# A change to a kernel

A Trainium2 kernel in raw Bass. Each change is traced through the code before it is run; then its result is given, and at the end why.

## The inputs

From the reference program:

~~~python
D_MODEL = 2048
BATCH = 1
SEQ = 256
DEPTH = 2
N_MIXERS = 4
DEEPNORM_ALPHA = (2.0 * DEPTH) ** 0.25
DEEPNORM_BETA = (8.0 * DEPTH) ** -0.25
LN_EPS = 1e-5
D_FF = 4 * D_MODEL
NEG_INF = -1e30
LRU_WIDTH = D_MODEL
LRU_BLOCKS = 8
LRU_BLOCK_W = LRU_WIDTH // LRU_BLOCKS
CONV_WIDTH = 4
LRU_C = 8.0
ATTN_HEAD_DIM = 128
ATTN_HEADS = D_MODEL // ATTN_HEAD_DIM
MOBA_BLOCK = 256
MOBA_TOPK = 3
MOBA_Q_CHUNK = 16
ROPE_THETA = 500000.0
ROPE_DIM = ATTN_HEAD_DIM // 4
RWKV_HEAD_DIM = 64
RWKV_HEADS = D_MODEL // RWKV_HEAD_DIM
RWKV_DECAY_LORA = 96
RWKV_AAA_LORA = 96
RWKV_GATE_LORA = 256
RWKV_LNX_EPS = 64e-5
POOL_WINDOWS = (2, 4, 8, 16)
POOL_GROUPS = len(POOL_WINDOWS)
POOL_GROUP_W = D_MODEL // POOL_GROUPS
kernel_name = "hybrid_rglru_moba_rwkv7_pool_deepnorm"
~~~

The reference program's inputs, by name, type and shape:

~~~text
x: float32 [1, 256, 2048]
ln_g: float32 [2, 2, 2048]
ln_b: float32 [2, 2, 2048]
mlp_w1: float32 [2, 2048, 8192]
mlp_w2: float32 [2, 8192, 2048]
rg_w_in: float32 [1, 2048, 4096]
rg_conv_w: float32 [1, 4, 2048]
rg_conv_b: float32 [1, 2048]
rg_gate_a_w: float32 [1, 8, 256, 256]
rg_gate_a_b: float32 [1, 8, 256]
rg_gate_x_w: float32 [1, 8, 256, 256]
rg_gate_x_b: float32 [1, 8, 256]
rg_lambda: float32 [1, 2048]
rg_w_out: float32 [1, 2048, 2048]
moba_w_qkv: float32 [1, 2048, 6144]
moba_w_out: float32 [1, 2048, 2048]
rwkv_mu: float32 [0, 6, 2048]
rwkv_w_rkv: float32 [0, 3, 2048, 2048]
rwkv_w0: float32 [0, 2048]
rwkv_w_w1: float32 [0, 2048, 96]
rwkv_w_w2: float32 [0, 96, 2048]
rwkv_a0: float32 [0, 2048]
rwkv_a_w1: float32 [0, 2048, 96]
rwkv_a_w2: float32 [0, 96, 2048]
rwkv_g_w1: float32 [0, 2048, 256]
rwkv_g_w2: float32 [0, 256, 2048]
rwkv_k_k: float32 [0, 2048]
rwkv_k_a: float32 [0, 2048]
rwkv_r_k: float32 [0, 32, 64]
rwkv_lnx_g: float32 [0, 2048]
rwkv_lnx_b: float32 [0, 2048]
rwkv_w_out: float32 [0, 2048, 2048]
pool_w: float32 [0, 4, 512, 512]
pool_scale: float32 [0, 2048]
~~~

## The kernel

This version passes the check below. Parts that the changes do not touch are left out, as marked.

~~~python
from contextlib import ExitStack
import numpy as np
import concourse.bass as bass
from concourse import mybir
F32 = mybir.dt.float32
F32R = mybir.dt.float32r
ALU = mybir.AluOpType
ACT = mybir.ActivationFunctionType
AX_X = mybir.AxisListType.X
P = 128
T = 256
D = 2048
NC = D // P
HALVES = T // P
GROUP = 4
NG = NC // GROUP
COLS = GROUP * P
KCH = 2
BLOCKS = NC // KCH
BLK = KCH * COLS
SPLITS = 4
AHEAD = 4
D_FF = 8192
SLABS = D_FF // D
LRU_BLOCKS = 8
LRU_W = D // LRU_BLOCKS
CONV = 4
LRU_C = 8.0
ROPE_HALF = 16
DEPTH = 2
ALPHA = (2.0 * DEPTH) ** 0.25
LN_EPS = 1e-5
QK_SCALE = 128 ** -0.5
NEG = -1e30
B_U = 0
B_GATES = B_U + NG * BLOCKS
B_G = B_GATES + BLOCKS
B_RO = B_G + NG * BLOCKS
B_MLP0 = B_RO + NG * BLOCKS
B_QKV = B_MLP0 + 2 * SLABS * NG * BLOCKS
B_MO = B_QKV + 3 * NG * BLOCKS
B_MLP1 = B_MO + NG * BLOCKS
B_END = B_MLP1 + 2 * SLABS * NG * BLOCKS
SLAB_BLOCKS = 2 * NG * BLOCKS
T_U, T_G, T_RO, T_MLP0, T_MO, T_MLP1 = 0, 4, 8, 12, 44, 48
R_X, R_CONV, R_RO, R_LN0, R_SQ0, R_LN1, R_ATT, R_LN2, R_SQ1 = 0, 8, 16, 24, 32, 64, 72, 80, 88
AHEAD_X = 2
LATE = AHEAD + BLOCKS - 1
START = AHEAD + 2
NEXT = LATE + 3
STEPS = NC // 2
HELD = BLOCKS - SPLITS
Z_DVE = 2 + NG
C_LNG, C_LNB, C_CONVW, C_CONVB, C_BA, C_BX, C_LAM = 0, 64, 128, 192, 208, 224, 240
def build_trunk(nc, x, ln_g, ln_b, mlp_w1, mlp_w2, rg_w_in, rg_conv_w, rg_conv_b, rg_gate_a_w,
                rg_gate_a_b, rg_gate_x_w, rg_gate_x_b, rg_lambda, rg_w_out, moba_w_qkv, moba_w_out,
                rope, out):
    with ExitStack() as ctx:
        def sb(name, shape, dt=F32):
            return ctx.enter_context(nc.sbuf_tensor(name, shape, dt))
        def sem(name):
            return ctx.enter_context(nc.semaphore(name))
        xin = sb("xin", [P, NC, 2, T], F32R)
        hid = sb("hid", [P, NC, 2, T], F32R)
# ... lines 65 to 68 left out
        e1 = sb("e1", [P, GROUP, T])
# ... lines 70 to 73 left out
        prm = sb("prm", [P, 256])
# ... lines 75 to 79 left out
        small = sb("small", [P, 8, NC])
        bnst = sb("bnst", [P, HALVES, NG, 6])
        mv = sb("mv", [P, HALVES, 2])
        tok = sb("tok", [P, 3, HALVES])
        stat = sb("stat", [P, 4, 8])
        ps = ctx.enter_context(nc.psum_tensor("ps", [P, 8, 512], F32))
        u3 = f1[:, :].rearrange("p (c t) -> p c t", t=T)
        r3 = f2[:, :].rearrange("p (c t) -> p c t", t=T)
        i3 = f3[:, :].rearrange("p (c t) -> p c t", t=T)
        acc = gate[:, :].rearrange("p (c t) -> p c t", t=T)
# ... lines 90 to 96 left out
        res = f1[:, :].rearrange("p (a n) -> p a n", a=HALVES)
        gain_row, bias_row = gate[:, 0:D], gate[:, D:2 * D]
        norm_t = f3[:, :].rearrange("p (c t) -> p c t", t=T)
        std, rstd, shift = tok[:, 0, :], tok[:, 1, :], tok[:, 2, :]
        stage_full = [sem(f"stage_full{s}") for s in range(BLOCKS)]
        x_loaded = [sem(f"x_loaded{k}") for k in range(BLOCKS)]
        prm_loaded = sem("prm_loaded")
# ... lines 104 to 106 left out
        pair_ready = sem("pair_ready")
        psum_free = sem("psum_free")
        xt_done = sem("xt_done")
# ... lines 110 to 120 left out
        conv_link = sem("conv_link")
        conv_hi = sem("conv_hi")
        sig_done = sem("sig_done")
        ui_sum = sem("ui_sum")
        b_ready = sem("b_ready")
        ui_ready = sem("ui_ready")
        tanh_done = sem("tanh_done")
        rec_root = sem("rec_root")
        rec_link = sem("rec_link")
# ... lines 130 to 142 left out
        ln_var = sem("ln_var")
        ln_root = sem("ln_root")
        ln_inv = sem("ln_inv")
        ln_shift = sem("ln_shift")
        z_dve = sem("z_dve")
        z_act = sem("z_act")
        v_done = sem("v_done")
        x_hi = sem("x_hi")
        qk_link = sem("qk_link")
# ... lines 152 to 166 left out
        def banks(half):
            return ps[:, 4 * half:4 * half + 4, :]
        def xt_bank(k):
            return ps[:, 4 + k % 4, :].rearrange("p (c t) -> p c t", t=T)
        def cols_of(w, first):
            return w.rearrange("(b k p) n -> b p k n", k=KCH, p=P)[:, :, :, bass.ds(first, COLS)]
        block = ctx.enter_context(nc.Block())
        @block.sync
        def _(sp):
            def load_block(src, kb, b):
                if b is not None:
                    sp.wait_ge(wl_done, b - (BLOCKS - 1))
                sp.dma_start(wst[:, kb, :].rearrange("p (k n) -> p k n", k=KCH), src)\
                  .then_inc(stage_full[kb], 16)
            def load_turn(w, col, b):
                col = sp.snap(col)
                src = cols_of(w, col)
                for kb in range(BLOCKS):
                    load_block(src[kb], kb, b + kb)
# ... lines 186 to 219 left out
            def load_rows(n):
                if n == 0:
                    sp.wait_ge(pair_ready, R_RO + BLOCKS)
                else:
                    sp.wait_ge(prepped, NG * (n + 1))
                for dst, src in ((gain_row, ln_g), (bias_row, ln_b)):
                    sp.dma_start(dst, src[n // 2, n % 2:n % 2 + 1, :].to_broadcast([P, D]))\
                      .then_inc(rows_loaded, 16)
# ... lines 228 to 253 left out
            for h in range(HALVES):
                for g in range(NG):
                    sp.wait_ge(out_done, h * NG + g + 1)
                    cols = slice(g * COLS, (g + 1) * COLS)
                    sp.dma_start(out[0, h * P:(h + 1) * P, cols], res[:, h, cols]).then_inc(stored, 16)
            sp.wait_ge(stored, 16 * HALVES * NG)
        @block.gpsimd
        def _(pool):
            pool.memset(ident[:, :], 0.0).then_inc(consts, 1)
            pool.memset(ones[:, :], 1.0 / D).then_inc(consts, 1)
            pool.memset(maskt[:, :], 0.0).then_inc(consts, 1)
            pool.wait_ge(consts, 3)
            pool.affine_select(out=ident[:, :], in_=ident[:, :], compare_op=ALU.not_equal, fill=1.0,
                               base=0, pattern=[[-1, P]], channel_multiplier=1).then_inc(consts, 1)
            for lo, base, n in ((0, 0, P), (P, P, 2 * P)):
                pool.affine_select(out=maskt[:, lo:lo + n], in_=maskt[:, lo:lo + n],
                                   compare_op=ALU.is_ge, fill=NEG, base=base,
                                   pattern=[[-1, n]], channel_multiplier=1).then_inc(consts, 1)
            pool.wait_ge(sig_done, 4)
            for g in range(NG):
                rows = slice(g * GROUP, (g + 1) * GROUP)
                if g >= 1:
                    pool.wait_ge(ui_ready, g)
                pool.tensor_tensor(e1[:, :, :], hid[:, rows, 0, :], hid[:, rows, 1, :], ALU.add)\
                    .then_inc(ui_sum, 1)
                pool.wait_ge(ui_sum, g + 1)
                pool.tensor_tensor(i3[:, rows, :], i3[:, rows, :], e1[:, :, :], ALU.mult)\
                    .then_inc(ui_ready, 1)
            for g in range(NG):
                rows = slice(g * GROUP, (g + 1) * GROUP)
                pool.wait_ge(rec_link, g + 1)
                pool.wait_ge(ui_ready, g + 1)
                pool.tensor_tensor(i3[:, rows, :], i3[:, rows, :], r3[:, rows, :], ALU.mult)\
                    .then_inc(b_ready, 1)
        @block.tensor
        def _(pe):
            def turn(src, half, b, ready, between={}):
                dst = banks(half)
                for kb in range(BLOCKS):
                    if kb in between:
                        between[kb]()
                    pe.wait_ge(pair_ready, ready + (kb + 1))
                    pe.wait_ge(wl_done, b + kb + 1)
                    for c in range(kb * KCH, (kb + 1) * KCH):
                        s = c // KCH % SPLITS
                        for n in range(GROUP):
                            w = slice(c % KCH * COLS + n * P, c % KCH * COLS + (n + 1) * P)
                            pe.matmul(dst[:, n, :], wh[:, s, w], src[:, c, :, :], start=(c == 0), stop=False)
                            mm = pe.matmul(dst[:, n, 0:T], wl[:, s, w], src[:, c, 0, :],
                                           start=False, stop=(c == NC - 1))
                    mm.then_inc(mm_done, 1)
            def token_step(half, a, c, part, low):
                s = c // KCH % SPLITS
                w = slice(c % KCH * COLS, (c % KCH + 1) * COLS)
                return pe.matmul(banks(half)[:, a, :], hid[:, c, part, a * P:(a + 1) * P],
                                 (wl if low else wh)[:, s, w], start=(c == 0 and part + low == 0),
                                 stop=(c == NC - 1 and low == 1))
            def token_turn(half, b, ready):
                for kb in range(BLOCKS):
                    pe.wait_ge(pair_ready, ready + (kb + 1))
                    pe.wait_ge(wl_done, b + kb + 1)
                    for c in range(kb * KCH, (kb + 1) * KCH):
                        for part, low in ((0, 0), (1, 0), (0, 1)):
                            for a in range(HALVES):
                                mm = token_step(half, a, c, part, low)
                    mm.then_inc(mm_done, 1)
# ... lines 320 to 340 left out
            def pair(src, b, ready, free):
                for j in range(2):
                    pe.wait_ge(psum_free, free + (j - 1))
                    turn(src, j, b + j * BLOCKS, ready)
            def input_pair(k):
                pe.wait_ge(x_loaded[k], 16)
                if k >= 4:
                    pe.wait_ge(pair_ready, R_X + k - 3)
                for q in range(KCH):
                    for h in range(HALVES):
                        c = k * KCH + q
                        mm = pe.transpose(xt_bank(k)[:, q, h * P:(h + 1) * P],
                                          f1[:, h * D + c * P:h * D + (c + 1) * P], ident[:, :])
                mm.then_inc(xt_done, 1)
            def parameters():
                pe.wait_ge(prm_loaded, 16 * 8)
                pe.wait_ge(pair_ready, R_X + 5)
                for k in range(2):
                    mm = pe.transpose(ps[:, 4, k * P:(k + 1) * P], f2[:, k * P:(k + 1) * P], ident[:, :])
                mm.then_inc(prm_t, 1)
            def keep_warm(times, warm_bank=3):
                for _ in range(times):
                    pe.matmul(ps[:, warm_bank, 0:P], ones[:, :], ones[:, :], start=True, stop=True)
# ... lines 364 to 373 left out
            for gt in range(4):
# ... lines 375 to 379 left out
                for half in range(2):
# ... lines 381 to 396 left out
                    mm.then_inc(mm_done, 1)
            pe.wait_ge(sig_done, 3)
            with pe.Fori(0, NG // 2) as h:
                for j in range(2):
                    if j == 1:
                        pe.wait_ge(sig_done, 4)
                    pe.wait_ge(psum_free, h * 2 + (T_G + j - 1))
                    turn(xin, j, B_G + h * (2 * BLOCKS) + j * BLOCKS, R_X)
            def token_pair(b, ready, free):
                for j in range(2):
                    pe.wait_ge(psum_free, free + (j - 1))
                    token_turn(j, b + j * BLOCKS, ready)
            def norm_pair(n, k):
                g = 2 * k // GROUP
                pe.wait_ge(z_dve, Z_DVE * n + g + 3)
                if g >= 2:
                    pe.wait_ge(z_act, 2 * n + g - 1)
                if k >= 4:
                    pe.wait_ge(v_done, STEPS * n + k - 3)
                for q in range(KCH):
                    for h in range(HALVES):
                        c = k * KCH + q
                        mm = pe.transpose(xt_bank(k)[:, q, h * P:(h + 1) * P], res[:, h, c * P:(c + 1) * P],
                                          ident[:, :])
                mm.then_inc(xt_done, 1)
            def last_pair(b, ready, free, n):
                pe.wait_ge(psum_free, free - 1)
                token_turn(0, b, ready)
                pe.wait_ge(psum_free, free)
                last_token_turn(b + BLOCKS, ready)
                if n == 3:
                    return
                for done, count, times in ((psum_free, free + 2, 3), (ln_var, 2 * n + 2, 3),
                                           (ln_root, 2 * n + 2, 2)):
                    pe.wait_ge(done, count)
                    keep_warm(times)
                for k in range(4):
                    norm_pair(n, k)
                keep_warm(6)
            def out_unit(b, ready, free, n):
                token_pair(b, ready, free)
                last_pair(b + 2 * BLOCKS, ready, free + 2, n)
            def rest_of_norm(n):
                return {kb: lambda kb=kb: norm_pair(n, kb + 3) for kb in range(1, STEPS - 3)}
# ... lines 441 to 446 left out
                def w2(s):
                    with pe.Fori(0, NG // 2) as h:
                        token_pair(b0 + NG * BLOCKS + s * SLAB_BLOCKS + h * (2 * BLOCKS),
                                   ready_h + s * (2 * NG), free + NG + s * (2 * NG) + h * 2)
                def w1(s):
                    with pe.Fori(0, NG // 2) as h:
                        pair(xin, b0 + s * SLAB_BLOCKS + h * (2 * BLOCKS), ready_x, free + s * (2 * NG) + h * 2)
# ... lines 454 to 465 left out
            for it in range(NG // 2):
                for j in range(2):
                    g = it * 2 + j
                    X, Y = banks(j), banks(1 - j)
# ... lines 470 to 512 left out
        def _(act):
            def split_hi(b, turn_no, off):
                kb = off % BLOCKS
                act.wait_ge(stage_full[kb], turn_no * 16 + 16 * (off // BLOCKS + 1))
                if not (isinstance(b, int) and b + off < SPLITS):
                    act.wait_ge(mm_done, b + (off - (SPLITS - 1)))
                act.activation(wh[:, off % SPLITS, :], wst[:, kb, :], ACT.Copy).then_inc(wh_done, 1)
            def splits(b, turn_no, lo=AHEAD, hi=AHEAD + BLOCKS):
                for off in range(lo, hi):
                    split_hi(b, turn_no, off)
            def take_hl(half, b, dst, done):
                act.wait_ge(mm_done, b + BLOCKS)
                act.activation(dst, banks(half)[:, :, T:2 * T], ACT.Copy).then_inc(done, 1)
            act.wait_ge(consts, 3)
            act.activation(eps[:, :], ones[:, 0:1], ACT.Copy, scale=LN_EPS * D).then_inc(eps_ready, 1)
            for k in range(BLOCKS):
                act.wait_ge(xt_done, k + 1)
                act.activation(xin[:, k * KCH:(k + 1) * KCH, 0, :], xt_bank(k), ACT.Copy).then_inc(xt_hi, 1)
                split_hi(0, 0, k)
            def conv_hi_part(g):
                act.wait_ge(conv_link, (g + 1) * (CONV - 1))
                act.activation(hid[:, g * GROUP:(g + 1) * GROUP, 0, :], e1[:, :, :], ACT.Copy)\
                   .then_inc(conv_hi, 1)
            def conv_start(g):
                act.wait_ge(psum_free, T_U + g + 1)
                if g >= 1:
                    act.wait_ge(pair_ready, R_CONV + 2 * g)
                for c in range(g * GROUP, (g + 1) * GROUP):
                    tap = C_CONVW + (CONV - 1) * NC + c
                    ins = act.activation(e1[:, c % GROUP, :], u3[:, c, :], ACT.Identity,
                                         scale=prm[:, tap:tap + 1], bias=prm[:, C_CONVB + c:C_CONVB + c + 1])
                ins.then_inc(conv_begun, 1)
            for t in range(NG):
                b = B_U + t * BLOCKS
                if t:
# ... lines 548 to 550 left out
                    if t == 1:
                        act.wait_ge(sp_abs, 1)
                        act.activation(small[:, 1, :], small[:, 0, :], ACT.Exp, scale=-1.0).then_inc(sp_exp, 1)
                    conv_hi_part(t - 1)
                splits(b, t, AHEAD + CONV, LATE)
# ... lines 556 to 570 left out
            act.wait_ge(sp_ready, 1)
            act.wait_ge(sig_done, 4)
            def decay(g):
                for c in range(g * GROUP, (g + 1) * GROUP):
                    act.activation(u3[:, c, :], r3[:, c, :], ACT.Exp, scale=small[:, 6, c:c + 1])
                for c in range(g * GROUP, (g + 1) * GROUP):
                    th = act.activation(r3[:, c, :], r3[:, c, :], ACT.Tanh, scale=small[:, 7, c:c + 1])
                th.then_inc(tanh_done, 1)
            def root(g):
                act.wait_ge(tanh_done, g + 1)
                act.activation(r3[:, g * GROUP:(g + 1) * GROUP, :], r3[:, g * GROUP:(g + 1) * GROUP, :],
                               ACT.Sqrt).then_inc(rec_root, 1)
            def gelu(g):
                act.wait_ge(psum_free, T_G + g + 1)
                act.activation(acc[:, g * GROUP:(g + 1) * GROUP, :], acc[:, g * GROUP:(g + 1) * GROUP, :],
                               ACT.Gelu_apprx_tanh).then_inc(gelu_done, 1)
            def product_hi(g):
                act.wait_ge(prod_done, g + 1)
                act.activation(hid[:, g * GROUP:(g + 1) * GROUP, 0, :], acc[:, g * GROUP:(g + 1) * GROUP, :],
                               ACT.Copy).then_inc(prod_hi, 1)
            work = (((2, decay, 0), (2, decay, 1)), ((2, decay, 2), (2, decay, 3)),
                    ((1, root, 0), (0, root, 1), (1, root, 2), (1, root, 3), (2, gelu, 0), (0, gelu, 1)),
                    ((0, product_hi, 0), (2, product_hi, 1), (2, gelu, 2), (0, product_hi, 2)))
            for t in range(NG):
                b, no = B_G + t * BLOCKS, B_G // BLOCKS + t
                off = AHEAD
                for n, what, g in work[t]:
                    splits(b, no, off, off + n)
                    off += n
                    what(g)
                splits(b, no, off, LATE)
                take_hl(t % 2, b, acc[:, t * GROUP:(t + 1) * GROUP, :], hl_copied)
                splits(b, no, LATE)
            gelu(NG - 1)
            product_hi(NG - 1)
            splits(b, no, LATE + 1, NEXT)
            def last_pair(b, no, n):
                splits(b, no, START, NEXT)
                b, no = b + BLOCKS, no + 1
                splits(b, no, START, BLOCKS)
                act.wait_ge(ln_var, 2 * n + 1)
                act.activation(std[:, 0:1], mv[:, 0, 1:2], ACT.Sqrt, bias=eps[:, 0:1]).then_inc(ln_root, 1)
                if n < 3:
                    splits(b, no, BLOCKS, BLOCKS + 1)
                    act.wait_ge(ln_inv, 2 * n + 1)
                    act.wait_ge(ln_shift, n + 1)
                    for g in (2, 3):
                        cols = slice(g * COLS, (g + 1) * COLS)
                        act.activation(res[:, 0, cols], res[:, 0, cols], ACT.Identity, scale=rstd[:, 0:1],
                                       bias=shift[:, 0:1]).then_inc(z_act, 1)
                        if g == 2:
                            splits(b, no, BLOCKS + 1, BLOCKS + 2)
                act.wait_ge(ln_var, 2 * n + 2)
                act.activation(std[:, 1:2], mv[:, 1, 1:2], ACT.Sqrt, bias=eps[:, 0:1]).then_inc(ln_root, 1)
                if n == 3:
                    return
                for k in range(STEPS):
                    act.wait_ge(xt_done, STEPS * (n + 1) + k + 1)
                    for q in range(KCH):
                        c = n * NC + k * KCH + q
                        ins = act.activation(norm_t[:, k * KCH + q, :], xt_bank(k)[:, q, :], ACT.Identity,
                                             scale=prm[:, C_LNG + c:C_LNG + c + 1],
                                             bias=prm[:, C_LNB + c:C_LNB + c + 1])
                    ins.then_inc(v_done, 1)
                    if k in (1, 2, 3, 4):
                        off = BLOCKS + 1 + k
                        splits(b, no, off, off + 1)
            def out_unit(b0, n):
                act.activation(tok[:, 1, 0:1], eps[:, 0:1], ACT.Sqrt)
                for j in range(2):
                    splits(b0 + j * BLOCKS, b0 // BLOCKS + j, START, NEXT)
                last_pair(b0 + 2 * BLOCKS, b0 // BLOCKS + 2, n)
            def mlp(b0, sq, n):
                def w1_turn(s, h, j):
                    b = b0 + s * SLAB_BLOCKS + h * (2 * BLOCKS) + j * BLOCKS
                    m = sq + s * NG + h * 2 + j
                    no = b0 // BLOCKS + s * (2 * NG) + h * 2 + j
                    splits(b, no, START, LATE)
                    take_hl(j, b, e1[:, :, :], sq_hl)
                    splits(b, no, LATE, LATE + 1)
                    act.wait_ge(sq_val, m + 1)
                    rows = bass.ds(h * (2 * GROUP) + j * GROUP, GROUP)
                    act.activation(hid[:, rows, 0, :], e2[:, :, :], ACT.Copy).then_inc(sq_hi, 1)
                    splits(b, no, LATE + 1, NEXT)
                def w1_turns(s):
                    with act.Fori(0, NG // 2) as h:
                        for j in range(2):
                            w1_turn(s, h, j)
                def w2_turns(s, h):
                    for j in range(2):
                        b = b0 + NG * BLOCKS + s * SLAB_BLOCKS + h * (2 * BLOCKS) + j * BLOCKS
                        splits(b, b0 // BLOCKS + NG + s * (2 * NG) + h * 2 + j, START, NEXT)
# ... lines 663 to 705 left out
        def _(dve):
            def split_lo(b, off):
                dve.wait_ge(wh_done, b + (off + 1))
                if not (isinstance(b, int) and b + off < SPLITS):
                    dve.wait_ge(mm_done, b + (off - (SPLITS - 1)))
                dve.tensor_tensor(wl[:, off % SPLITS, :], wst[:, off % BLOCKS, :], wh[:, off % SPLITS, :],
                                  ALU.subtract).then_inc(wl_done, 1)
            def splits(b, lo=AHEAD, hi=AHEAD + BLOCKS):
                for off in range(lo, hi):
                    split_lo(b, off)
            def add_hh(half, dst, copied, n):
                dve.wait_ge(copied, n)
                return dve.tensor_tensor(dst, dst, banks(half)[:, :, 0:T], ALU.add)
# ... lines 719 to 725 left out
            def link(ins):
                links[0] += 1
                ins.then_inc(sp_link, 1)
                dve.wait_ge(sp_link, links[0])
            lam = prm[:, C_LAM:C_LAM + NC]
            absl, y, den, s, z, p, neg8, pos4 = (small[:, k, :] for k in range(8))
            def softplus_abs():
                dve.wait_ge(prm_t, 1)
                dve.tensor_copy(prm[:, :], ps[:, 4, 0:256]).then_inc(prm_ready, 1)
                dve.wait_ge(prm_ready, 1)
                link(dve.tensor_scalar(den, lam, -1.0, None, ALU.mult))
                dve.tensor_tensor(absl, lam, den, ALU.max).then_inc(sp_abs, 1)
            def softplus_start():
                dve.wait_ge(sp_exp, 1)
                link(dve.tensor_scalar(den, y, 2.0, None, ALU.add))
                link(dve.reciprocal(den, den))
                link(dve.tensor_tensor(s, y, den, ALU.mult))
                link(dve.tensor_tensor(z, s, s, ALU.mult))
                link(dve.tensor_scalar(p, z, 1.0 / 17, None, ALU.mult))
            def softplus_series():
                for k in range(15, 1, -2):
                    link(dve.scalar_tensor_tensor(out=p, in0=p, scalar=1.0 / k, in1=z, op0=ALU.add,
                                                  op1=ALU.mult))
                link(dve.scalar_tensor_tensor(out=p, in0=p, scalar=1.0, in1=s, op0=ALU.add, op1=ALU.mult))
                link(dve.tensor_scalar(den, lam, -1.0, 0.0, ALU.mult, ALU.max))
                link(dve.scalar_tensor_tensor(out=p, in0=p, scalar=2.0, in1=den, op0=ALU.mult, op1=ALU.add))
                link(dve.tensor_scalar(neg8, p, -LRU_C, None, ALU.mult))
                dve.tensor_scalar(pos4, p, LRU_C / 2, None, ALU.mult).then_inc(sp_ready, 1)
            def conv_step(g, k):
                if k == 1:
                    dve.wait_ge(conv_begun, g + 1)
                else:
                    dve.wait_ge(conv_link, g * (CONV - 1) + k - 1)
                for q in range(GROUP):
                    c = g * GROUP + q
                    col = C_CONVW + (CONV - 1 - k) * NC + c
                    ins = dve.scalar_tensor_tensor(out=e1[:, q, k:T], in0=u3[:, c, 0:T - k],
                                                   scalar=prm[:, col:col + 1], in1=e1[:, q, k:T],
                                                   op0=ALU.mult, op1=ALU.add)
                ins.then_inc(conv_link, 1)
            def conv_lo(g):
                rows = slice(g * GROUP, (g + 1) * GROUP)
                dve.wait_ge(conv_hi, g + 1)
                dve.tensor_tensor(hid[:, rows, 1, :], e1[:, :, :], hid[:, rows, 0, :], ALU.subtract)\
                   .then_inc(pair_ready, 2)
            for t in range(NG):
                b = B_U + t * BLOCKS
# ... lines 773 to 783 left out
                (lambda: None, softplus_start, softplus_series, lambda: None)[t]()
                add_hh(t % 2, u3[:, t * GROUP:(t + 1) * GROUP, :], hl_copied, t + 1).then_inc(psum_free, 1)
                splits(b, LATE)
            g = NG - 1
            for k in range(1, CONV):
                conv_step(g, k)
            splits(B_GATES, AHEAD, AHEAD + 1)
            conv_lo(g)
            splits(B_GATES, AHEAD + 1)
            def root(g):
                rows = slice(g * GROUP, (g + 1) * GROUP)
                dve.wait_ge(rec_root, g + 1)
                dve.scalar_tensor_tensor(out=r3[:, rows, :], in0=u3[:, rows, :], scalar=1.0,
                                         in1=r3[:, rows, :], op0=ALU.add, op1=ALU.mult).then_inc(rec_link, 1)
            def states(g):
                dve.wait_ge(b_ready, g + 1)
                for c in range(g * GROUP, (g + 1) * GROUP):
                    ins = dve.tensor_tensor_scan(out=r3[:, c, :], data0=u3[:, c, :], data1=i3[:, c, :],
                                                 initial=0.0, op0=ALU.mult, op1=ALU.add)
                ins.then_inc(h_ready, 1)
            def product(g):
                rows = slice(g * GROUP, (g + 1) * GROUP)
                dve.wait_ge(h_ready, g + 1)
                dve.wait_ge(gelu_done, g + 1)
                dve.tensor_tensor(acc[:, rows, :], acc[:, rows, :], r3[:, rows, :], ALU.mult)\
                   .then_inc(prod_done, 1)
            def product_lo(g):
                rows = slice(g * GROUP, (g + 1) * GROUP)
                dve.wait_ge(prod_hi, g + 1)
                dve.tensor_tensor(hid[:, rows, 1, :], acc[:, rows, :], hid[:, rows, 0, :], ALU.subtract)\
                   .then_inc(pair_ready, 2)
            work = ((), (),
                    ((1, root, 0), (0, root, 1), (1, root, 2), (0, root, 3), (1, states, 0), (1, states, 1)),
                    ((0, product, 0), (0, product_lo, 0), (1, states, 2), (0, product, 1), (1, product_lo, 1),
                     (1, states, 3), (0, product, 2), (1, product_lo, 2)))
            for t in range(NG):
                b = B_G + t * BLOCKS
                off = AHEAD
# ... lines 822 to 831 left out
            splits(b, LATE + 1, NEXT)
            def cols_for(g):
                return slice(g * COLS, (g + 1) * COLS)
            def prepare(n, g):
# ... lines 836 to 851 left out
            def add_turn(half, b, cols):
                dve.wait_ge(mm_done, b + BLOCKS)
                dve.tensor_tensor(res[:, :, cols], res[:, :, cols], banks(half)[:, 0:HALVES, :], ALU.add)\
                   .then_inc(psum_free, 1)
            def statistics(g, free):
                dve.wait_ge(psum_free, free)
                for h in range(HALVES):
                    dve.bn_stats(bnst[:, h, g, :], res[:, h, cols_for(g)]).then_inc(ln_stat, 1)
            def last_turn(b, free, n):
                g = NG - 1
                def add_half(h):
                    if h == 0:
                        dve.wait_ge(ln_half, n + 1)
                    else:
                        dve.wait_ge(mm_done, b + BLOCKS)
                    ins = dve.tensor_tensor(res[:, h, cols_for(g)], res[:, h, cols_for(g)], ps[:, 4 + h, :], ALU.add)
                    if h == 0:
                        ins.then_inc(ln_added, 1)
                        dve.wait_ge(ln_added, n + 1)
                    else:
                        ins.then_inc(psum_free, 1)
                        dve.wait_ge(psum_free, free + 1)
                    dve.bn_stats(bnst[:, h, g, :], res[:, h, cols_for(g)]).then_inc(ln_stat, 1)
                    dve.wait_ge(ln_stat, 8 * n + 7 + h)
                    dve.bn_aggr(mv[:, h, :], bnst[:, h, :, :].rearrange("p g s -> p (g s)")).then_inc(ln_var, 1)
                def inverse(h):
                    dve.wait_ge(ln_root, 2 * n + h + 1)
                    dve.reciprocal(rstd[:, h:h + 1], std[:, h:h + 1]).then_inc(ln_inv, 1)
                    dve.wait_ge(ln_inv, 2 * n + h + 1)
                def z(h, g):
                    dve.tensor_scalar(res[:, h, cols_for(g)], res[:, h, cols_for(g)], mv[:, h, 0:1], rstd[:, h:h + 1],
                                      ALU.subtract, ALU.mult).then_inc(z_dve, 1)
                def split_norm(k):
                    rows = slice(k * KCH, (k + 1) * KCH)
                    dve.wait_ge(v_done, STEPS * n + k + 1)
                    dve.tensor_copy(xin[:, rows, 0, :], norm_t[:, rows, :]).then_inc(x_hi, 1)
                    dve.wait_ge(x_hi, STEPS * n + k + 1)
                    dve.tensor_tensor(xin[:, rows, 1, :], norm_t[:, rows, :], xin[:, rows, 0, :], ALU.subtract)\
                       .then_inc(pair_ready, 1)
                def finish(h):
                    dve.wait_ge(rows_loaded, 32 * 4)
                    for g in range(NG):
                        dve.scalar_tensor_tensor(out=res[:, h, cols_for(g)], in0=res[:, h, cols_for(g)],
                                                 scalar=mv[:, h, 0:1], in1=gain_row[:, cols_for(g)],
                                                 op0=ALU.subtract, op1=ALU.mult).then_inc(out_link, 1)
                    inverse(h)
                    for g in range(NG):
                        dve.wait_ge(out_link, NG * h + g + 1)
                        dve.scalar_tensor_tensor(out=res[:, h, cols_for(g)], in0=res[:, h, cols_for(g)],
                                                 scalar=rstd[:, h:h + 1], in1=bias_row[:, cols_for(g)],
                                                 op0=ALU.mult, op1=ALU.add).then_inc(out_done, 1)
                splits(b, START, BLOCKS)
                add_half(0)
# ... lines 905 to 908 left out
                    dve.wait_ge(ln_var, 2 * n + 2)
                    finish(1)
                    return
                splits(b, BLOCKS, BLOCKS + 1)
                inverse(0)
                dve.scalar_tensor_tensor(out=shift[:, 0:1], in0=mv[:, 0, 0:1], scalar=-1.0, in1=rstd[:, 0:1],
                                         op0=ALU.mult, op1=ALU.mult).then_inc(ln_shift, 1)
                for g0 in range(2):
                    z(0, g0)
                splits(b, BLOCKS + 1, BLOCKS + 2)
                add_half(1)
                inverse(1)
                for g0 in range(NG):
                    z(1, g0)
                for k in range(STEPS):
                    split_norm(k)
                    if k < 4:
                        off = BLOCKS + 2 + k
                        splits(b, off, off + 1)
            def out_unit(b0, free, n):
                for t in range(NG):
                    b = b0 + t * BLOCKS
                    prepare(n - 1, t)
                    if t == NG - 1:
                        last_turn(b, free + t, n)
                        return
                    splits(b, START, LATE)
                    dve.wait_ge(prepped, NG * n + t + 1)
                    add_turn(t % 2, b, cols_for(t))
                    splits(b, LATE, NEXT)
                    statistics(t, free + t + 1)
# ... lines 940 to 954 left out
                def w1_turns(s):
                    with dve.Fori(0, NG // 2) as h:
                        for j in range(2):
                            w1_turn(s, h, j)
# ... lines 959 to 1044 left out
_INS = ["x", "ln_g", "ln_b", "mlp_w1", "mlp_w2", "rg_w_in", "rg_conv_w", "rg_conv_b", "rg_gate_a_w",
        "rg_gate_a_b", "rg_gate_x_w", "rg_gate_x_b", "rg_lambda", "rg_w_out", "moba_w_qkv", "moba_w_out"]
def rope_table():
    inv = np.float32(500000.0) ** (-np.arange(0, 32, 2, dtype=np.float32) / np.float32(32))
    ang = np.arange(T, dtype=np.float32)[None, :] * inv.astype(np.float32)[:, None]
    cos, sin = np.cos(ang).astype(np.float32), np.sin(ang).astype(np.float32)
    return np.stack([np.concatenate([cos, cos]), np.concatenate([-sin, sin])], axis=1)
def kernel(**inputs):
# ... lines 1053 to 1058 left out
    for name, value in given.items():
        a = np.ascontiguousarray(value)
        arrays[f"in_{name}_dram"] = a
        args.append(nc.dram_tensor(f"in_{name}_dram", a.shape, mybir.dt.from_np(a.dtype),
                                   kind="ExternalInput").ap())
    out = nc.dram_tensor("out_dram", (1, T, D), F32, kind="ExternalOutput").ap()
# ... lines 1065 to 1068 left out
~~~

## The check

Each version is built for the chip and then run in the instruction-level simulator with its race detector on. The run must end, and the outputs must be finite and agree with the reference within bounds. A version can fail by a data race, a semaphore race, a deadlock, NaN or inf, wrong values, a read of memory that it has not written, or a refusal by the build. The simulator fills memory that was never written with NaN and refuses most reads of bytes that still belong to an earlier tile. The race detector takes semaphore waits and drains, with what follows from them, as order. Queue order serves between TensorE's matmuls and transposes, except in the row-tile case below; on another engine it does not order a compute instruction's write after an earlier compute instruction's read, whatever the distance. It also counts as data races, when nothing orders them, two engines on one PSUM bank and 32-partition quadrant, reads included; two matmuls from different row tiles of one tiling mode into one bank and quadrant; and two Pool instructions in which different Q7 cores both read or both write the same 16 partitions, the cores being counted from each operand's start partition. A wait on an engine's compute instruction covers its earlier compute instructions. Most reads of SBUF or PSUM bytes last written under another tensor's name are refused, padding included.

## Change 1, to the kernel above

~~~diff
--- before.py
+++ after.py
@@ -50,7 +50,7 @@
 NEXT = LATE + 3
 STEPS = NC // 2
 HELD = BLOCKS - SPLITS
-Z_DVE = 2 + NG
+EARLY = 2
 C_LNG, C_LNB, C_CONVW, C_CONVB, C_BA, C_BX, C_LAM = 0, 64, 128, 192, 208, 224, 240
 def build_trunk(nc, x, ln_g, ln_b, mlp_w1, mlp_w2, rg_w_in, rg_conv_w, rg_conv_b, rg_gate_a_w,
                 rg_gate_a_b, rg_gate_x_w, rg_gate_x_b, rg_lambda, rg_w_out, moba_w_qkv, moba_w_out,
@@ -80,7 +80,7 @@
         small = sb("small", [P, 8, NC])
         bnst = sb("bnst", [P, HALVES, NG, 6])
         mv = sb("mv", [P, HALVES, 2])
-        tok = sb("tok", [P, 3, HALVES])
+        tok = sb("tok", [P, 2, HALVES])
         stat = sb("stat", [P, 4, 8])
         ps = ctx.enter_context(nc.psum_tensor("ps", [P, 8, 512], F32))
         u3 = f1[:, :].rearrange("p (c t) -> p c t", t=T)
@@ -97,7 +97,7 @@
         res = f1[:, :].rearrange("p (a n) -> p a n", a=HALVES)
         gain_row, bias_row = gate[:, 0:D], gate[:, D:2 * D]
         norm_t = f3[:, :].rearrange("p (c t) -> p c t", t=T)
-        std, rstd, shift = tok[:, 0, :], tok[:, 1, :], tok[:, 2, :]
+        std, rstd = tok[:, 0, :], tok[:, 1, :]
         stage_full = [sem(f"stage_full{s}") for s in range(BLOCKS)]
         x_loaded = [sem(f"x_loaded{k}") for k in range(BLOCKS)]
         prm_loaded = sem("prm_loaded")
@@ -121,7 +121,6 @@
         conv_link = sem("conv_link")
         conv_hi = sem("conv_hi")
         sig_done = sem("sig_done")
-        ui_sum = sem("ui_sum")
         b_ready = sem("b_ready")
         ui_ready = sem("ui_ready")
         tanh_done = sem("tanh_done")
@@ -143,9 +142,10 @@
         ln_var = sem("ln_var")
         ln_root = sem("ln_root")
         ln_inv = sem("ln_inv")
-        ln_shift = sem("ln_shift")
         z_dve = sem("z_dve")
-        z_act = sem("z_act")
+        z_pool = sem("z_pool")
+        v_hi = sem("v_hi")
+        v_dve = sem("v_dve")
         v_done = sem("v_done")
         x_hi = sem("x_hi")
         qk_link = sem("qk_link")
@@ -269,22 +269,12 @@
                 pool.affine_select(out=maskt[:, lo:lo + n], in_=maskt[:, lo:lo + n],
                                    compare_op=ALU.is_ge, fill=NEG, base=base,
                                    pattern=[[-1, n]], channel_multiplier=1).then_inc(consts, 1)
-            pool.wait_ge(sig_done, 4)
-            for g in range(NG):
-                rows = slice(g * GROUP, (g + 1) * GROUP)
-                if g >= 1:
-                    pool.wait_ge(ui_ready, g)
-                pool.tensor_tensor(e1[:, :, :], hid[:, rows, 0, :], hid[:, rows, 1, :], ALU.add)\
-                    .then_inc(ui_sum, 1)
-                pool.wait_ge(ui_sum, g + 1)
-                pool.tensor_tensor(i3[:, rows, :], i3[:, rows, :], e1[:, :, :], ALU.mult)\
-                    .then_inc(ui_ready, 1)
-            for g in range(NG):
-                rows = slice(g * GROUP, (g + 1) * GROUP)
-                pool.wait_ge(rec_link, g + 1)
-                pool.wait_ge(ui_ready, g + 1)
-                pool.tensor_tensor(i3[:, rows, :], i3[:, rows, :], r3[:, rows, :], ALU.mult)\
-                    .then_inc(b_ready, 1)
+            for n in range(3):
+                for g in range(NG):
+                    cols = slice(g * COLS, (g + 1) * COLS)
+                    pool.wait_ge(ln_inv, 2 * n + 1)
+                    pool.tensor_scalar(res[:, 0, cols], res[:, 0, cols], mv[:, 0, 0:1], rstd[:, 0:1],
+                                       ALU.subtract, ALU.mult).then_inc(z_pool, 1)
         @block.tensor
         def _(pe):
             def turn(src, half, b, ready, between={}):
@@ -408,11 +398,12 @@
                     token_turn(j, b + j * BLOCKS, ready)
             def norm_pair(n, k):
                 g = 2 * k // GROUP
-                pe.wait_ge(z_dve, Z_DVE * n + g + 3)
-                if g >= 2:
-                    pe.wait_ge(z_act, 2 * n + g - 1)
+                pe.wait_ge(z_pool, NG * n + g + 1)
+                pe.wait_ge(z_dve, NG * n + g + 1)
                 if k >= 4:
                     pe.wait_ge(v_done, STEPS * n + k - 3)
+                    if k - 4 < EARLY:
+                        pe.wait_ge(v_dve, EARLY * n + k - 3)
                 for q in range(KCH):
                     for h in range(HALVES):
                         c = k * KCH + q
@@ -432,7 +423,7 @@
                     keep_warm(times)
                 for k in range(4):
                     norm_pair(n, k)
-                keep_warm(6)
+                keep_warm(3)
             def out_unit(b, ready, free, n):
                 token_pair(b, ready, free)
                 last_pair(b + 2 * BLOCKS, ready, free + 2, n)
@@ -531,15 +522,13 @@
                 split_hi(0, 0, k)
             def conv_hi_part(g):
                 act.wait_ge(conv_link, (g + 1) * (CONV - 1))
-                act.activation(hid[:, g * GROUP:(g + 1) * GROUP, 0, :], e1[:, :, :], ACT.Copy)\
-                   .then_inc(conv_hi, 1)
+                rows = slice(g * GROUP, (g + 1) * GROUP)
+                act.activation(hid[:, rows, 0, :], acc[:, rows, :], ACT.Copy).then_inc(conv_hi, 1)
             def conv_start(g):
                 act.wait_ge(psum_free, T_U + g + 1)
-                if g >= 1:
-                    act.wait_ge(pair_ready, R_CONV + 2 * g)
                 for c in range(g * GROUP, (g + 1) * GROUP):
                     tap = C_CONVW + (CONV - 1) * NC + c
-                    ins = act.activation(e1[:, c % GROUP, :], u3[:, c, :], ACT.Identity,
+                    ins = act.activation(acc[:, c, :], u3[:, c, :], ACT.Identity,
                                          scale=prm[:, tap:tap + 1], bias=prm[:, C_CONVB + c:C_CONVB + c + 1])
                 ins.then_inc(conv_begun, 1)
             for t in range(NG):
@@ -588,9 +577,10 @@
                 act.wait_ge(prod_done, g + 1)
                 act.activation(hid[:, g * GROUP:(g + 1) * GROUP, 0, :], acc[:, g * GROUP:(g + 1) * GROUP, :],
                                ACT.Copy).then_inc(prod_hi, 1)
-            work = (((2, decay, 0), (2, decay, 1)), ((2, decay, 2), (2, decay, 3)),
-                    ((1, root, 0), (0, root, 1), (1, root, 2), (1, root, 3), (2, gelu, 0), (0, gelu, 1)),
-                    ((0, product_hi, 0), (2, product_hi, 1), (2, gelu, 2), (0, product_hi, 2)))
+            work = (((1, decay, 0), (2, decay, 1), (2, decay, 2)),
+                    ((1, decay, 3), (2, root, 0), (0, root, 1), (1, root, 2), (1, root, 3)),
+                    ((6, gelu, 0), (0, gelu, 1)),
+                    ((1, product_hi, 0), (1, product_hi, 1), (1, gelu, 2), (1, product_hi, 2)))
             for t in range(NG):
                 b, no = B_G + t * BLOCKS, B_G // BLOCKS + t
                 off = AHEAD
@@ -599,6 +589,7 @@
                     off += n
                     what(g)
                 splits(b, no, off, LATE)
+                act.wait_ge(ui_ready, t + 1)
                 take_hl(t % 2, b, acc[:, t * GROUP:(t + 1) * GROUP, :], hl_copied)
                 splits(b, no, LATE)
             gelu(NG - 1)
@@ -611,29 +602,22 @@
                 act.wait_ge(ln_var, 2 * n + 1)
                 act.activation(std[:, 0:1], mv[:, 0, 1:2], ACT.Sqrt, bias=eps[:, 0:1]).then_inc(ln_root, 1)
                 if n < 3:
-                    splits(b, no, BLOCKS, BLOCKS + 1)
-                    act.wait_ge(ln_inv, 2 * n + 1)
-                    act.wait_ge(ln_shift, n + 1)
-                    for g in (2, 3):
-                        cols = slice(g * COLS, (g + 1) * COLS)
-                        act.activation(res[:, 0, cols], res[:, 0, cols], ACT.Identity, scale=rstd[:, 0:1],
-                                       bias=shift[:, 0:1]).then_inc(z_act, 1)
-                        if g == 2:
-                            splits(b, no, BLOCKS + 1, BLOCKS + 2)
+                    splits(b, no, BLOCKS, BLOCKS + 3)
                 act.wait_ge(ln_var, 2 * n + 2)
                 act.activation(std[:, 1:2], mv[:, 1, 1:2], ACT.Sqrt, bias=eps[:, 0:1]).then_inc(ln_root, 1)
                 if n == 3:
                     return
                 for k in range(STEPS):
                     act.wait_ge(xt_done, STEPS * (n + 1) + k + 1)
+                    dst = xin[:, :, 0, :] if k < EARLY else norm_t
                     for q in range(KCH):
                         c = n * NC + k * KCH + q
-                        ins = act.activation(norm_t[:, k * KCH + q, :], xt_bank(k)[:, q, :], ACT.Identity,
+                        ins = act.activation(dst[:, k * KCH + q, :], xt_bank(k)[:, q, :], ACT.Identity,
                                              scale=prm[:, C_LNG + c:C_LNG + c + 1],
                                              bias=prm[:, C_LNB + c:C_LNB + c + 1])
                     ins.then_inc(v_done, 1)
-                    if k in (1, 2, 3, 4):
-                        off = BLOCKS + 1 + k
+                    if k in (1, 2, 3):
+                        off = BLOCKS + 2 + k
                         splits(b, no, off, off + 1)
             def out_unit(b0, n):
                 act.activation(tok[:, 1, 0:1], eps[:, 0:1], ACT.Sqrt)
@@ -759,14 +743,14 @@
                 for q in range(GROUP):
                     c = g * GROUP + q
                     col = C_CONVW + (CONV - 1 - k) * NC + c
-                    ins = dve.scalar_tensor_tensor(out=e1[:, q, k:T], in0=u3[:, c, 0:T - k],
-                                                   scalar=prm[:, col:col + 1], in1=e1[:, q, k:T],
+                    ins = dve.scalar_tensor_tensor(out=acc[:, c, k:T], in0=u3[:, c, 0:T - k],
+                                                   scalar=prm[:, col:col + 1], in1=acc[:, c, k:T],
                                                    op0=ALU.mult, op1=ALU.add)
                 ins.then_inc(conv_link, 1)
             def conv_lo(g):
                 rows = slice(g * GROUP, (g + 1) * GROUP)
                 dve.wait_ge(conv_hi, g + 1)
-                dve.tensor_tensor(hid[:, rows, 1, :], e1[:, :, :], hid[:, rows, 0, :], ALU.subtract)\
+                dve.tensor_tensor(hid[:, rows, 1, :], acc[:, rows, :], hid[:, rows, 0, :], ALU.subtract)\
                    .then_inc(pair_ready, 2)
             for t in range(NG):
                 b = B_U + t * BLOCKS
@@ -790,11 +774,18 @@
             splits(B_GATES, AHEAD, AHEAD + 1)
             conv_lo(g)
             splits(B_GATES, AHEAD + 1)
+            def gated_input(g):
+                rows = slice(g * GROUP, (g + 1) * GROUP)
+                dve.wait_ge(sig_done, 2 * (g // 2) + 2)
+                dve.tensor_tensor(i3[:, rows, :], i3[:, rows, :], acc[:, rows, :], ALU.mult).then_inc(ui_ready, 1)
             def root(g):
                 rows = slice(g * GROUP, (g + 1) * GROUP)
                 dve.wait_ge(rec_root, g + 1)
                 dve.scalar_tensor_tensor(out=r3[:, rows, :], in0=u3[:, rows, :], scalar=1.0,
                                          in1=r3[:, rows, :], op0=ALU.add, op1=ALU.mult).then_inc(rec_link, 1)
+                dve.wait_ge(ui_ready, g + 1)
+                dve.wait_ge(rec_link, g + 1)
+                dve.tensor_tensor(i3[:, rows, :], i3[:, rows, :], r3[:, rows, :], ALU.mult).then_inc(b_ready, 1)
             def states(g):
                 dve.wait_ge(b_ready, g + 1)
                 for c in range(g * GROUP, (g + 1) * GROUP):
@@ -812,10 +803,11 @@
                 dve.wait_ge(prod_hi, g + 1)
                 dve.tensor_tensor(hid[:, rows, 1, :], acc[:, rows, :], hid[:, rows, 0, :], ALU.subtract)\
                    .then_inc(pair_ready, 2)
-            work = ((), (),
-                    ((1, root, 0), (0, root, 1), (1, root, 2), (0, root, 3), (1, states, 0), (1, states, 1)),
-                    ((0, product, 0), (0, product_lo, 0), (1, states, 2), (0, product, 1), (1, product_lo, 1),
-                     (1, states, 3), (0, product, 2), (1, product_lo, 2)))
+            work = (((1, gated_input, 0), (1, gated_input, 1), (1, gated_input, 2), (1, gated_input, 3)),
+                    ((3, root, 0), (1, root, 1), (1, root, 2), (1, root, 3)),
+                    ((1, states, 0), (1, states, 1), (2, states, 2), (2, states, 3)),
+                    ((0, product, 0), (1, product_lo, 0), (0, product, 1), (1, product_lo, 1),
+                     (2, product, 2), (1, product_lo, 2)))
             for t in range(NG):
                 b = B_G + t * BLOCKS
                 off = AHEAD
@@ -878,14 +870,27 @@
                     dve.wait_ge(ln_root, 2 * n + h + 1)
                     dve.reciprocal(rstd[:, h:h + 1], std[:, h:h + 1]).then_inc(ln_inv, 1)
                     dve.wait_ge(ln_inv, 2 * n + h + 1)
-                def z(h, g):
-                    dve.tensor_scalar(res[:, h, cols_for(g)], res[:, h, cols_for(g)], mv[:, h, 0:1], rstd[:, h:h + 1],
+                def z(g):
+                    dve.tensor_scalar(res[:, 1, cols_for(g)], res[:, 1, cols_for(g)], mv[:, 1, 0:1], rstd[:, 1:2],
                                       ALU.subtract, ALU.mult).then_inc(z_dve, 1)
                 def split_norm(k):
                     rows = slice(k * KCH, (k + 1) * KCH)
+                    if k < EARLY:
+                        dve.wait_ge(xt_done, STEPS * (n + 1) + k + 1)
+                        for q in range(KCH):
+                            c = n * NC + k * KCH + q
+                            ins = dve.tensor_scalar(norm_t[:, k * KCH + q, :], xt_bank(k)[:, q, :],
+                                                    prm[:, C_LNG + c:C_LNG + c + 1],
+                                                    prm[:, C_LNB + c:C_LNB + c + 1], ALU.mult, ALU.add)
+                        ins.then_inc(v_dve, 1)
+                        dve.wait_ge(v_dve, EARLY * n + k + 1)
+                        dve.wait_ge(v_done, STEPS * n + k + 1)
+                        dve.tensor_tensor(xin[:, rows, 1, :], norm_t[:, rows, :], xin[:, rows, 0, :],
+                                          ALU.subtract).then_inc(pair_ready, 1)
+                        return
                     dve.wait_ge(v_done, STEPS * n + k + 1)
                     dve.tensor_copy(xin[:, rows, 0, :], norm_t[:, rows, :]).then_inc(x_hi, 1)
-                    dve.wait_ge(x_hi, STEPS * n + k + 1)
+                    dve.wait_ge(x_hi, (STEPS - EARLY) * n + k - EARLY + 1)
                     dve.tensor_tensor(xin[:, rows, 1, :], norm_t[:, rows, :], xin[:, rows, 0, :], ALU.subtract)\
                        .then_inc(pair_ready, 1)
                 def finish(h):
@@ -909,17 +914,12 @@
                     dve.wait_ge(ln_var, 2 * n + 2)
                     finish(1)
                     return
-                splits(b, BLOCKS, BLOCKS + 1)
                 inverse(0)
-                dve.scalar_tensor_tensor(out=shift[:, 0:1], in0=mv[:, 0, 0:1], scalar=-1.0, in1=rstd[:, 0:1],
-                                         op0=ALU.mult, op1=ALU.mult).then_inc(ln_shift, 1)
-                for g0 in range(2):
-                    z(0, g0)
-                splits(b, BLOCKS + 1, BLOCKS + 2)
+                splits(b, BLOCKS, BLOCKS + 2)
                 add_half(1)
                 inverse(1)
                 for g0 in range(NG):
-                    z(1, g0)
+                    z(g0)
                 for k in range(STEPS):
                     split_norm(k)
                     if k < 4:
~~~

### Trace

1. The diff, in order.
- Constants: `Z_DVE` goes, `EARLY = 2` comes.
- `tok` shrinks to [P, 2, HALVES]. `shift`, `ln_shift`, `ui_sum` and `z_act` go. `z_pool`, `v_hi` and `v_dve` come, and `v_hi` is never used in the printed lines.
- Pool: the gated-input work on e1/hid/i3/r3 goes. Normalisation of `res[:, 0, cols]` comes, for n = 0..2 and four groups.
- PE: `norm_pair` waits on `z_pool`, `z_dve` and, for k = 4 and 5, `v_dve`. `keep_warm(6)` becomes 3.
- ACT: the convolution works in `acc` instead of e1, and `conv_start` loses its `pair_ready` wait. The `work` table is rearranged, and a `ui_ready` wait precedes `take_hl`.
- ACT `last_pair`: the z part goes, and k = 0, 1 write `xin[:, :, 0, :]` directly from `xt_bank(k)`.
- DVE: the convolution uses `acc`, `gated_input` comes, and `root` gains the b product. The `work` table is rearranged.
- DVE `last_turn`: z covers half 1 only. `split_norm(k < EARLY)` reads `xt_bank(k)` itself, and the `x_hi` count is shifted.

2. Convolution in `acc`. Group g uses `acc[:, 4g:4g+4, :]`, disjoint per group, so the removed wait on `pair_ready` protected only the e1 slot that all groups shared. The first write is `conv_start`, over all T columns. Step k = 1 waits `conv_begun` g+1, and k = 2, 3 wait `conv_link` 3g+1 and 3g+2. `conv_hi_part` waits 3(g+1), and `conv_lo` waits `conv_hi`. The chain is complete.

3. Does `take_hl` in the G turns overwrite `acc` before `gated_input` reads it? Turn t writes group t after `act.wait_ge(ui_ready, t + 1)`, and `gated_input(t)` raises `ui_ready` to t+1. The DVE queue makes the increments in order g = 0..3. That wait closes the question.

4. Can that wait deadlock? ACT in turn 0 has issued offsets 4..10 (LATE = 4+8-1 = 11) before it. DVE runs offsets 4, 5, 6, 7, each followed by `gated_input` 0..3, needing `sig_done` 2, 2, 4, 4. ACT has already passed `act.wait_ge(sig_done, 4)`. Those `wh_done` values come before the ACT wait, so no cycle.

5. Turn 1. ACT: offset 4, decay(3), offsets 5 and 6, root(0), root(1), offset 7, root(2), offset 8, root(3). DVE: offsets 4..6, root(0), 7, root(1), 8, root(2), 9, root(3). Each DVE root needs an ACT root that precedes any DVE result it would need. Within `root`, the product waits `ui_ready` g+1 and `rec_link` g+1. Turn 2: DVE takes 6 offsets (4..9) and ACT 6, both below 11; `states` waits `b_ready`.

6. Turn 3. DVE: product(0), offset 4, product_lo(0), product(1), 5, product_lo(1), 6, 7, product(2), 8, product_lo(2). ACT: 4, product_hi(0), 5, product_hi(1), 6, gelu(2), 7, product_hi(2). DVE offset 7 needs `wh` of 7, which ACT issues before waiting for `prod_done` 3. gelu(2) needs `psum_free` T_G+3, given by turn 2. The order is workable.

7. Pool normalisation. All operands are SBUF, which Pool may access. `rstd[:, 0:1]` comes from `inverse(0)`, whose `ln_inv` reaches 2n+1. That wait also covers DVE's earlier `add_half(0)` and `bn_aggr` on half 0. Pool touches only `res[:, 0]`, and DVE's following `add_half(1)` touches half 1. `norm_pair` waits `z_pool` 4n+g+1; for n = 0 that is 1..4, for n = 2 9..12, matching four increments per n. `z_dve` likewise has four per n. Each Pool instruction has its own columns. The counts close.

8. Split offsets in `last_pair`. ACT: `splits(b, no, BLOCKS, BLOCKS + 3)` gives 8, 9, 10, then k = 1, 2, 3 give 11, 12, 13, ending at NEXT = 14. DVE: 8, 9 before `add_half(1)`, then k = 0..3 give 10..13. ACT offset 10 needs `mm_done` b+7, which the last turn supplies. DVE's offset 11, after its k = 1, needs only ACT's k = 1 part. No wait circle here.

9. Counts for `x_hi`: k = 2 waits 6n+1 and k = 7 waits 6n+6; six increments per n. `v_dve` has two per n: n = 0, 1, 2 give 1..2, 3..4, 5..6, and PE for k = 4, 5 waits 2n+1, 2n+2. Bank reuse by PE is therefore ordered against both readers.

10. Question: what orders the two readers of `xt_bank(k)` against each other for k = 0 and 1? Take n = 0, k = 0. The bank is `ps[:, 4 + k % 4, :]`, so bank 4, all partitions. PE raises `xt_done` to 9. ACT holds `act.wait_ge(xt_done, STEPS * (n + 1) + k + 1)`, value 9, then two activations read bank 4 into `xin` and `v_done` becomes 1. DVE holds `dve.wait_ge(xt_done, ...)`, also 9, then two `tensor_scalar` read bank 4 into `norm_t` and `v_dve` becomes 1.

11. Does a wait elsewhere close it? DVE's `dve.wait_ge(v_done, STEPS * n + k + 1)` stands after its bank reads and guards only the subtraction. ACT never waits on `v_dve`; only PE does. ACT's preceding waits (`ln_var` 2, `ln_root` by itself) and DVE's preceding `z` and `inverse(1)` lie before the transposes. No path leads from ACT's read to DVE's read of bank 4, or back.

12. For k = 1, bank 5: ACT may have passed its k = 0 part and DVE its own. DVE's k = 0 wait on `v_done` 1 orders only ACT's k = 0 read before DVE's k = 1 read. The two k = 1 reads are again unordered. At k = 2 only ACT reads the bank, so those are clean. The pattern repeats for n = 1 and 2.

13. ACT's and DVE's reads of the same bytes would be harmless in SBUF, but in PSUM they are not. The Trainium skill's PSUM page states that ScalarE and VectorE reading one bank and 32-partition quadrant together raise `PSUM_COLLISION`, reads against reads included. The check counts the same pair as a data race. The detector looks for ordering, so missing the overlap in time would not clear it.

14. Remaining places. The ACT write to `xin` rows 0..3 follows the final PE and DVE work of the unit through `xt_done` and its waits; lines inside `prepare` and `mlp` are partly left out, so nothing is claimed of them. DVE's read of `xin` hi waits `v_done`, and `norm_t` is ordered by `v_dve`. `keep_warm(3)` changes only a count.

15. Weighing: the earlier phases show no closed cycle and no missing wait. The unordered pair on banks 4 and 5 is present on every schedule, first at the n = 0 normalisation. The forecast is a data race reported as a PSUM bank conflict between ACT's activation and DVE's `tensor_scalar`.

Verdict before the run: it fails with a data race (chance of passing: 4 in 100).

### Result

The version failed with a data race.

~~~text
PsumBankConflict: PSUM bank conflict (core 0): Activation READ(ps) and the earlier DVE READ(ps) both use PSUM bank 4, partitions 0-31, and nothing orders them: the earlier instruction is DVE instruction #257 and engine Activation is only synchronized with DVE instructions through #252.
Prior Instruction I-12260 : DVE TensorScalarPtr out=[dt.float32@f3_set+256:[[4096, 128], [1, 256]]] in=[dt.float32@ps_set+2304:[[4096, 128], [1, 256]], dt.float32@prm_set+1:[[256, 128], [1, 1]], dt.float32@prm_set+65:[[256, 128], [1, 1]]] op0=AluOpType.mult reverse0=False op1=AluOpType.add reverse1=False apply_transpose=False is_tensor_scalar_addr=False is_scalar_tensor_tensor=False is_tensor_tensor_scan=False negate_second_output=False  update:S[v_dve]++1
Current Instruction I-10116 : ACT Activation wait:S[xt_done]>=9 out=[dt.float32r@xin_set:[[8192, 128], [1, 256]]] in=[dt.float32@ps_set+2048:[[4096, 128], [1, 256]], dt.float32@prm_set+64:[[256, 128], [1, 1]], dt.float32@prm_set:[[256, 128], [1, 1]], 0] func=ActivationFunctionType.Identity 
~~~

## Trying a fix

Steps 10 to 12 found this fault. The message's Activation I-10116, `xt_done` >= 9, and DVE I-12260, which raises `v_dve`, are the two bank 4 readers at n = 0, k = 0; ACT is synchronized with DVE only through #252, not #257. Moving the existing `v_done` wait ahead of DVE's reads supplies the order.

~~~diff
--- before.py
+++ after.py
@@ -877,5 +877,5 @@
                     rows = slice(k * KCH, (k + 1) * KCH)
                     if k < EARLY:
-                        dve.wait_ge(xt_done, STEPS * (n + 1) + k + 1)
+                        dve.wait_ge(v_done, STEPS * n + k + 1)
                         for q in range(KCH):
                             c = n * NC + k * KCH + q
@@ -885,5 +885,4 @@
                         ins.then_inc(v_dve, 1)
                         dve.wait_ge(v_dve, EARLY * n + k + 1)
-                        dve.wait_ge(v_done, STEPS * n + k + 1)
                         dve.tensor_tensor(xin[:, rows, 1, :], norm_t[:, rows, :], xin[:, rows, 0, :],
                                           ALU.subtract).then_inc(pair_ready, 1)
~~~

`v_done` at 8n+k+1 follows both ACT reads of the bank, and ACT itself waited for `xt_done`, so DVE's reads follow the transpose and ACT's reads. The same wait already preceded DVE's subtraction, and ACT never waits for `v_dve`, so no circle forms. PE still waits for both readers before reusing banks 4 and 5. The remaining risk is a fault later in the run, hidden so far by the early stop. Chance of passing: 90 in 100.

The patched version passed the check.

The run confirms that `dve.wait_ge(v_done, STEPS * n + k + 1)` placed before DVE's reads clears the reported fault and that no later one shows in the check; it was not run on a chip. The patch cures the fault and keeps the `EARLY` path. It gives up the overlap of ACT's and DVE's reads of one bank, which is the fault itself. ACT could instead wait on `v_dve` before its reads, with DVE's waits left as change 1 has them; that was not run.

## Why change 1 failed

The rule is in the check and on the Trainium skill's PSUM page: two engines may not use one bank and quadrant at once, reads included, and disjoint columns do not help. Before the change ACT alone read the transposes of `norm_pair` from these banks, and DVE read the SBUF copy `norm_t` after `v_done`. On a chip overlapping reads raise the error, and colliding readers mostly get wrong data, near the edge of the overlap even without the error being raised.

The trace in hindsight. Steps 10 and 11 decided it. Step 12's same claim for bank 5 follows from the code, not the message.

The path argument of steps 10 and 11 holds, but step 11 has three false asides. "ACT never waits on `v_dve`; only PE does" is wrong in its second half: DVE waits on it too, in `dve.wait_ge(v_dve, EARLY * n + k + 1)`, though that wait follows its own bank reads and orders nothing against ACT. The second is "ACT's preceding waits (`ln_var` 2, `ln_root` by itself)": ACT increments `ln_root` with `.then_inc(ln_root, 1)` and never waits on it in the printed lines; its waits there on `ln_var` are 2n+1 and 2n+2. The third is that DVE's preceding `z` lies before the transposes: for k = 0 and 1 `norm_pair` waits only for `z_dve` 4n+1, so `z(1)` to `z(3)` may run beside or after those transposes. The finding is unaffected.

The offsets (ACT 8 to 10 then 11 to 13, DVE 8, 9 then 10 to 13) and the `x_hi`, `z_pool` and `v_dve` counts recount correctly. The patched version keeps the `acc` convolution, the Pool normalisation, the reordered `work` tables and the early path with its counts, and its pass settles those doubts for the check. Step 14 left `prepare` and `mlp` open, and the pass found no fault there.

To carry over. When two engines use one PSUM bank and 32-partition quadrant, reads included and whatever the columns, look for a path of waits from one access to the other. A shared producer semaphore alone orders neither reader against the other.
